# Two-layer sequence model with three gated branches, merge and output projection

A Trainium2 kernel in raw Bass, and a series of changes to it. Each change is traced through the code, then its result is given.

Each of two layers normalises the input, runs four head trips that feed three branches, then merges the branches over twelve trips and adds an output projection over four trips. SyncE streams weight blocks into a ring of three `raw` buffers, GpSimd splits each into a high part `whi` and a remainder `wlo`, and TensorE multiplies them by equally split activations into the PSUM buffers `dense`, `m01` and `m23`. ScalarE and VectorE empty PSUM and do the activations, scans and elementwise work in shared SBUF slots, and branch results pass through DRAM. The five engines run their own programs and are ordered only by semaphores: each `Event` counts increments, and `at` turns phase, layer and index into the threshold that a wait uses.

## The inputs

The reference program's inputs, by name, type and shape:

~~~text
x: float32 [1, 1024, 1024]
norm_g: float32 [2, 1024]
w_in: float32 [2, 1024, 5896]
conv_w: float32 [2, 4, 1024]
conv_b: float32 [2, 1024]
hgrn_lb: float32 [2, 512]
hgrn_norm_g: float32 [2, 128]
attn_sinks: float32 [2, 8]
mlstm_gate_b: float32 [2, 8]
mlstm_norm_g: float32 [2, 512]
w_mg: float32 [2, 1024, 3072]
b_mg: float32 [2, 3072]
w_br: float32 [2, 3, 512, 1024]
w_out: float32 [2, 1024, 1024]
final_g: float32 [1024]
~~~

## The kernel

This version passes the check below. Parts that the changes do not touch are left out, as marked.

~~~python
from contextlib import ExitStack
import numpy as np
import concourse.bass as bass
from concourse import mybir
F32 = mybir.dt.float32
F32R = mybir.dt.float32r
I32 = mybir.dt.int32
ALU = mybir.AluOpType
ACT = mybir.ActivationFunctionType
AX = mybir.AxisListType.X
P = 128
DEPTH = 2
D = 1024
T = 1024
KB = D // P
NT = T // P
HALF = 512
HEADS = 4
BR = 512
CHUNK = 64
EPS = 1e-6
TINY = 1e-30
NEG = -1e30
SCALE = float(P) ** -0.5
SCALE_B = float(CHUNK) ** -0.5
THETA = 500000.0
LEVELS = 7
AQ, AF, AI, AZ, BQ, BK, BV, BZ = 0, 512, 1024, 1536, 2048, 2560, 2688, 2816
CQ, CK, CV, CIF, CO, CZ = 3328, 3840, 4352, 4864, 4872, 5384
RING = 3
BEHIND = (2, 2, 3)
C_ID, C_ONE, C_ROT, C_NEG, C_LVL = 0, 128, 256, 384, 512
C_COS = C_LVL + 64 * LEVELS
C_SIN = C_COS + T
C_END = C_SIN + T
R_CW, R_CB, R_LB, R_CG, R_AG, R_NG, R_FG, R_END = 0, 64, 80, 88, 96, 98, 114, 122
PHASES = {"pro": 1, "head": 4, "mid": 1, "branch": 3, "merge": 12, "join": 1, "out": 4}
OWN = {"pool": {"pro": 3, "head": 11, "merge": 3, "out": 2},
       "act": {"pro": 4, "head": 7},
       "dve": {"pro": 17, "head": 100, "merge": 2}}
class Event:
    def __init__(self, sem, first, per, by):
        self.sem, self.first, self.per, self.by = sem, first, per, by
        self.layer = sum(per.get(p, 0) * n for p, n in PHASES.items())
    def at(self, here, k):
        phase, layer, index = here
        before = 0
        for p, n in PHASES.items():
            if p == phase:
                break
            before += self.per.get(p, 0) * n
        value = layer * (self.layer * self.by) + (self.first + (before + k) * self.by)
        if self.per.get(phase, 0) and not (isinstance(index, int) and index == 0):
            value = value + index * (self.per[phase] * self.by)
        return self.sem, value
def constants():
    c = np.zeros((P, C_END), np.float32)
    k = np.arange(P)
# ... lines 59 to 88 left out
def tiles(ap):
    return ap.rearrange("p (t c) -> p t c", c=P)
def build(nc, x, norm_g, w_in, conv_w, conv_b, hgrn_lb, hgrn_norm_g, attn_sinks, mlstm_gate_b,
          mlstm_norm_g, w_mg, b_mg, w_br, w_out, final_g, consts, dups, out):
    ctx = ExitStack()
    with ctx:
        base = [-(-nc.sbuf_base // 64) * 64]
        def place(name, cols, dt=F32, at=None):
            t = nc.alloc_sbuf_tensor_at(name, [P, cols], dt, offset=base[0] if at is None else at)
            if at is None:
                base[0] += -(-cols // 8) * 32
            return t[:, :]
# ... lines 101 to 128 left out
        def S(n):
            return slots[:, n, :]
        aq, ak, avt, cq, ck, cvt, bq, z0, z1, z2 = (S(n) for n in range(10))
        ast, cst_v = avt, cvt
        W = [S(10 + n) for n in range(9)]
# ... lines 134 to 140 left out
        psum = ctx.enter_context(nc.psum_tensor("psum", [P, 8 * HALF], F32))
# ... lines 142 to 144 left out
        x_d = nc.dram_tensor("x_feature_major", [KB, P, T], F32, kind="Internal").ap()
        u_d = nc.dram_tensor("branch_outputs", [3, HEADS, P, T], F32, kind="Internal").ap()
        row_d = nc.dram_tensor("gate_rows", [5, HEADS, T], F32, kind="Internal").ap()
        dec_d = nc.dram_tensor("decay_rows", [1, HEADS * NT], F32, kind="Internal").ap()
        def event(name, first=0, by=1, **per):
            return Event(ctx.enter_context(nc.semaphore(name)), first, per, by)
        landed = [event(f"w_landed{s}", by=16, pro=1, head=(4, 4, 3)[s], merge=1, out=(1, 1, 0)[s]) for s in range(RING)]
        split = event("w_split", first=1, pro=3, head=11, merge=3, out=2)
        block_done = event("block_done", first=1, pro=3, head=11, merge=3, out=2)
        emptied = [event("dense0_emptied", pro=2, head=6, merge=1, out=1),
                   event("dense1_emptied", pro=1, head=5, merge=1, out=1)]
        setup_in = event("setup_landed", by=16)
        setup_t = event("setup_transposed")
        setup_c = event("setup_copied")
        x_in = [event("x_landed0", by=16), event("x_landed1", by=16)]
        x_t = event("x_transposed")
        x_c = event("x_copied")
# ... lines 162 to 171 left out
        k_rot = event("k_duplicated", pro=4)
        k_cos = event("k_duplicate_read", pro=4)
        kd_done = event("keys_ready", pro=2)
        v_copied = event("v_copied", pro=1)
        v_t = event("v_transposed", pro=1)
        v_tok = event("v_by_token", pro=1)
        v_sh = event("v_shifted", by=16, pro=2)
        if_copied = event("gate_rows_copied", pro=1)
        f_moved = event("f_rows_moved", by=16, pro=1)
        r_abs = event("f_abs", pro=1)
        r_scan = event("rows_scanned", pro=1)
        r_sums = event("row_sums_ready", pro=1)
        r_inter = event("inter_rows", pro=1)
# ... lines 185 to 196 left out
        b_d = event("b_shifted", head=4)
        b_e = event("b_exp", head=4)
        b_p = event("b_probs", head=4)
        b_pt = event("b_probs_transposed", head=4)
        b_ptc = event("b_probs_copied", head=4)
        b_o = event("b_out", head=4)
        b_done = event("b_done", head=1)
        b_st = event("b_stored", by=16, head=1)
        a_q = event("a_q", head=1)
        a_sig = event("a_sigmoid", head=1)
        a_f = event("a_f", head=1)
        a_ln = event("a_log_f", head=1)
        a_v = event("a_v_copied", head=1)
        a_vt = event("a_v_transposed", head=1)
# ... lines 211 to 226 left out
        a_o = event("a_out", head=1)
        a_oc = event("a_out_copied", head=1)
        a_sq = event("a_squared", head=1)
        a_ss = event("a_sum", head=1)
        a_rs = event("a_rstd", head=1)
        a_z = event("a_gate", head=1)
        a_done = event("a_done", head=1)
        a_stored = event("a_stored", by=16, head=1)
        c_qc = event("c_q_bias", head=1)
        c_kc = event("c_k_bias", head=1)
        c_qt = event("c_q_convolved", head=1)
        c_q = event("c_q", head=1)
        c_k = event("c_k", head=1)
        c_v = event("c_v_copied", head=1)
# ... lines 241 to 258 left out
        c_h = event("c_h", head=1)
        c_sq = event("c_squared", head=1)
        c_ss = event("c_sum", head=1)
        c_rs = event("c_rstd", head=1)
        c_zo = event("c_output_gate", head=1)
        c_zz = event("c_gate", head=1)
        c_done = event("c_done", head=1)
        c_stored = event("c_stored", by=16, head=1)
        cleared = event("merge_cleared", head=0, mid=1)
        u_in = event("u_landed", by=16, branch=1)
        u_hi = event("u_hi_ready", branch=4)
        u_lo = event("u_lo_ready", branch=4)
        g_sig = event("g_sigmoid", merge=2)
        br_done = event("branch_products", merge=1)
        br_taken = event("branch_taken", merge=2)
        m_hi = event("merged_hi", join=KB)
        m_lo = event("merged_lo", join=KB)
        xo_in = [event("x_old_landed0", by=16, out=1), event("x_old_landed1", by=16, out=1)]
        x_dst = event("x_stored", by=16, pro=1)
        fin = event("final_step")
        fin_t = event("final_transposed")
# ... lines 280 to 282 left out
        passed = ctx.enter_context(nc.semaphore("waits_passed"))
        own = {}
        for name, per in OWN.items():
            own[name] = event(name + "_step", **per)
        block = ctx.enter_context(nc.Block())
        def once(ev, k):
            return ev.sem, ev.first + k * ev.by
        def last(ev, k=0):
            return ev.sem, ev.first + (DEPTH * ev.layer + k) * ev.by
        def plain(eng):
            eng.sem_inc(passed, 1)
        def layers(eng, pro, head, mid, branch, merge, join, outs, calm=False):
            with eng.Fori(0, DEPTH, 1) as layer:
                pro(("pro", layer, 0), layer)
                if calm:
                    plain(eng)
                with eng.Fori(0, 2, 1) as g:
                    with eng.Fori(0, 2, 1) as j:
                        i = g * 2 + j
                        head(("head", layer, i), layer, i, g)
                mid(("mid", layer, 0), layer)
                if calm:
                    plain(eng)
                with eng.Fori(0, 3, 1) as b:
                    branch(("branch", layer, b), ("merge", layer, b * 4), b)
                    if calm:
                        plain(eng)
                    with eng.Fori(0, 4, 1) as d:
                        merge(("merge", layer, b * 4 + d), layer, b, d)
                join(("join", layer, 0), layer)
                if calm:
                    plain(eng)
                with eng.Fori(0, 4, 1) as e:
                    outs(("out", layer, e), layer, e)
        def nothing(*_):
            pass
        @block.sync
        def _(sp):
            def load(here, j, src):
                sp.wait_ge(*split.at(here, j - BEHIND[min(j, 2)] + 1))
                s = j % RING
                sp.dma_start(raw[s].rearrange("p (k n) -> p k n", k=src.shape[1]), src).then_inc(landed[s].sem, 16)
            def cols(w, layer, c0, n=P):
                return w[bass.ds(layer, 1), :, bass.ds(c0, n)].rearrange("l (k p) n -> p (l k) n", p=P)
            def pro(here, layer):
                for j, c0 in enumerate((BK, BV, CIF)):
                    load(here, j, cols(w_in, layer, c0))
            def head(here, layer, i, g):
                for j, c0 in enumerate((BQ, BZ, AQ, AF, AI, CQ, CK, CV, AZ, CO, CZ)):
                    load(here, j, cols(w_in, layer, i * P + c0))
            def merge(here, layer, b, d):
                for j in range(2):
                    load(here, j, cols(w_mg, layer, b * D + d * 256 + j * P))
                src = w_br[bass.ds(layer, 1), bass.ds(b, 1), :, bass.ds(d * 256, 256)]
                load(here, 2, src.rearrange("l b (k p) n -> p (l b k) n", p=P))
            def outs(here, layer, e):
                for j in range(2):
                    load(here, j, cols(w_out, layer, e * 256 + j * P))
            layers(sp, pro, head, nothing, nothing, merge, nothing, outs)
        @block.gpsimd
        def _(pool):
            pool.sem_inc(split.sem, 1)
            step = own["pool"]
            def halve(here, j):
                s = j % RING
                pool.wait_ge(*landed[s].at(here, j // RING + 1))
                pool.wait_ge(*block_done.at(here, j - BEHIND[min(j, 2)] + 1))
                plain(pool)
                pool.tensor_copy(whi[s], raw[s]).then_inc(step.sem, 1)
                pool.wait_ge(*step.at(here, j + 1))
                pool.tensor_tensor(wlo[s], raw[s], whi[s].bitcast(F32), ALU.subtract).then_inc(split.sem, 1)
            def body(n):
                def run(here, *rest):
                    for j in range(n):
                        halve(here, j)
                return run
            layers(pool, body(3), body(11), nothing, nothing, body(3), nothing, body(2))
        @block.tensor
        def _(pe):
            def transposes(src, dst, n0=0, n1=NT):
                for n in range(n0, n1):
                    ins = pe.transpose(dst[:, (n - n0) * P:(n - n0 + 1) * P], src[:, n * P:(n + 1) * P], ident)
                return ins
            def project(here, j, kk, hi, lo, dst, w0=0, step=P):
                s = j % RING
                for half in range(2):
                    t = slice(half * HALF, (half + 1) * HALF)
                    n = 0
                    for k in range(kk):
                        w = slice(k * step + w0, k * step + w0 + P)
                        for ww, xx in ((whi[s], hi), (wlo[s], hi), (whi[s], lo)):
                            ins = pe.matmul(dst[:, t], ww[:, w], xx[:, k, t], start=(n == 0), stop=(n == 3 * kk - 1))
                            n += 1
                return ins
            def wait_block(here, j, d, k):
                pe.wait_ge(*split.at(here, j + 1))
                pe.wait_ge(*emptied[d].at(here, k))
            pe.wait_ge(*once(setup_in, 12))
            pe.transpose(m01[:, 0:R_END], W[8][0:R_END, 0:P], ident[0:R_END, 0:R_END])
            pe.transpose(m01[:, 128:128 + DEPTH * 24], W[8][0:DEPTH * 24, P:2 * P], ident[0:DEPTH * 24, 0:DEPTH * 24]).then_inc(setup_t.sem, 1)
            for n in range(NT):
                pe.wait_ge(*once(x_in[n % 2], n // 2 + 1))
                if n >= 2:
                    pe.wait_ge(*once(x_c, n - 1))
                dst = dense[n % 2]
                src = W[n % 2]
                for k in range(KB):
                    ins = pe.transpose(dst[:, k * P:(k + 1) * P], src[:, k * P:(k + 1) * P], ident)
                ins.then_inc(x_t.sem, 1)
            pe.wait_ge(*once(x_c, NT))
            pe.sem_inc(block_done.sem, 1)
            def pro(here, layer):
                pe.wait_ge(*sq_sum.at(here, 8))
                for half in range(2):
                    ins = pe.matmul(m01[:, half * HALF:(half + 1) * HALF], ones, W[0][:, half * HALF:(half + 1) * HALF], start=True, stop=True)
                ins.then_inc(ssq.sem, 1)
                pe.wait_ge(*h_lo.at(here, 8))
                wait_block(here, 0, 0, 0)
                project(here, 0, KB, hhi, hlo, dense[0]).then_inc(block_done.sem, 1)
                wait_block(here, 1, 1, 0)
                project(here, 1, KB, hhi, hlo, dense[1]).then_inc(block_done.sem, 1)
                pe.wait_ge(*k_copied.at(here, 1))
                pe.wait_ge(*dup_in.at(here, 1))
                for g in range(2):
                    for r in range(2):
                        if g:
                            pe.wait_ge(*k_cos.at(here, r + 1))
                        dst = (m01, m23)[r]
                        for half in range(2):
                            ins = pe.matmul(dst[:, half * HALF:(half + 1) * HALF], z2[:, (2 * r + g) * P:(2 * r + g + 1) * P],
                                            W[0][:, half * HALF:(half + 1) * HALF], start=True, stop=True)
                        ins.then_inc(k_rot.sem, 1)
                wait_block(here, 2, 0, 1)
                project(here, 2, KB, hhi, hlo, dense[0]).then_inc(block_done.sem, 1)
                pe.wait_ge(*v_copied.at(here, 1))
                pe.wait_ge(*k_cos.at(here, 4))
                transposes(W[2], m01).then_inc(v_t.sem, 1)
                pe.wait_ge(*r_in.at(here, 3))
                plain(pe)
                pe.transpose(mb[2][:, 0:32], z0[0:32, 0:P], ident[0:32, 0:32])
                pe.transpose(mb[2][:, 32:64], z0[0:32, P:2 * P], ident[0:32, 0:32]).then_inc(r_t.sem, 1)
            def head(here, layer, i, g):
                def dense_block(j):
                    wait_block(here, j, j % 2, j // 2)
                    project(here, j, KB, hhi, hlo, dense[j % 2]).then_inc(block_done.sem, 1)
                def level(n):
                    h = 64 >> n
# ... lines 430 to 442 left out
                pe.wait_ge(*b_q.at(here, 1))
                pe.wait_ge(*c_done.at(here, 0))
                for half in range(2):
                    t = slice(half * HALF, (half + 1) * HALF)
# ... lines 447 to 478 left out
                pe.wait_ge(*a_v.at(here, 1))
                pe.wait_ge(*b_done.at(here, 1))
                transposes(avt, m01).then_inc(a_vt.sem, 1)
                pe.wait_ge(*a_k.at(here, 1))
# ... lines 483 to 552 left out
                ins.then_inc(c_ss.sem, 1)
            def merge(here, layer, b, d):
                for j in range(2):
                    wait_block(here, j, j, 0)
                    project(here, j, KB, hhi, hlo, dense[j]).then_inc(block_done.sem, 1)
                pe.wait_ge(*split.at(here, 3))
                pe.wait_ge(*u_lo.at(("branch", layer, b), 4))
                pe.wait_ge(*br_taken.at(here, 0))
                project(here, 2, 4, uhi, ulo, m01, 0, 256).then_inc(br_done.sem, 1)
                project(here, 2, 4, uhi, ulo, m23, P, 256).then_inc(block_done.sem, 1)
            def join(here, layer):
                pe.wait_ge(*m_lo.at(here, KB))
            def outs(here, layer, e):
                for j in range(2):
                    wait_block(here, j, j, 0)
                    project(here, j, KB, hhi, hlo, dense[j]).then_inc(block_done.sem, 1)
            layers(pe, pro, head, nothing, nothing, merge, join, outs, True)
            pe.wait_ge(*once(fin, 8))
# ... lines 571 to 578 left out
                    ins = pe.transpose(dense[n % 2][:, k * P:(k + 1) * P], xs[:, k, n * P:(n + 1) * P], ident)
                ins.then_inc(fin_t.sem, 1)
        @block.scalar
        def _(act):
            step = own["act"]
            LNEXP = "natural_log_exp_and_others"
            rows = W[8]
            loads = [
                (cst, consts),
                (rows[R_CW:R_CW + 64, 0:P], conv_w.rearrange("l w (j c) -> (l w j) c", c=P)),
                (rows[R_CB:R_CB + 16, 0:P], conv_b.rearrange("l (j c) -> (l j) c", c=P)),
                (rows[R_LB:R_LB + 8, 0:P], hgrn_lb.rearrange("l (j c) -> (l j) c", c=P)),
                (rows[R_CG:R_CG + 8, 0:P], mlstm_norm_g.rearrange("l (j c) -> (l j) c", c=P)),
# ... lines 592 to 599 left out
            for dst, src in loads:
                act.dma_start(dst, src).then_inc(setup_in.sem, 16)
            act.preload_act_table_set(LNEXP)
            act.wait_ge(*once(setup_c, 4))
# ... lines 604 to 609 left out
            def pro(here, layer):
                n = [0]
                def mine():
                    n[0] += 1
                    act.wait_ge(*step.at(here, n[0]))
                act.wait_ge(*x_ready.at(here, 0))
                act.dma_start(x_d.rearrange("k p t -> p k t"), xs).then_inc(x_dst.sem, 16)
                act.dma_start(z2[:, 0:4 * P], dups).then_inc(dup_in.sem, 16)
                for k in range(KB):
                    if k >= 2:
                        act.wait_ge(*sq_sum.at(here, k - 1))
                    act.activation(W[1 + k % 2], xs[:, k, :], ACT.Square).then_inc(sq.sem, 1)
                act.preload_act_table_set(LNEXP)
                act.wait_ge(*ssq.at(here, 1))
                act.activation(W[3], m01, ACT.Ln, bias=EPS, scale=1.0 / D).then_inc(step.sem, 1)
                mine()
                act.activation(W[3], W[3], ACT.Exp, scale=-0.5).then_inc(rstd.sem, 1)
                for k in range(KB):
                    act.wait_ge(*hn.at(here, k + 1))
                    act.activation(hhi[:, k, :], W[4 + k % 2], ACT.Copy).then_inc(h_hi.sem, 1)
                act.wait_ge(*h_lo.at(here, 8))
                act.wait_ge(*block_done.at(here, 1))
                act.activation(W[0], dense[0], ACT.Copy).then_inc(k_copied.sem, 1)
                act.wait_ge(*k_copied.at(here, 1))
                act.sem_inc(emptied[0].sem, 1)
                act.wait_ge(*block_done.at(here, 2))
                act.activation(W[2], dense[1], ACT.Copy).then_inc(v_copied.sem, 1)
                act.wait_ge(*v_copied.at(here, 1))
                act.sem_inc(emptied[1].sem, 1)
                act.wait_ge(*v_t.at(here, 1))
                act.activation(vtok, m01, ACT.Copy).then_inc(v_tok.sem, 1)
                act.wait_ge(*v_tok.at(here, 1))
                act.dma_start(vsh[0:64, 0:7 * P], vtok[64:128, 0:7 * P]).then_inc(v_sh.sem, 16)
                act.dma_start(vsh[64:128, 0:7 * P], vtok[0:64, P:8 * P]).then_inc(v_sh.sem, 16)
                act.wait_ge(*if_copied.at(here, 1))
                act.dma_start(W[4][0:4, :], W[3][4:8, :]).then_inc(f_moved.sem, 16)
                act.wait_ge(*f_moved.at(here, 1))
                act.activation(W[5][0:4, :], W[4][0:4, :], ACT.Abs).then_inc(step.sem, 1)
                mine()
                act.activation(W[5][0:4, :], W[5][0:4, :], ACT.Exp, scale=-1.0).then_inc(step.sem, 1)
                mine()
                act.activation(W[5][0:4, :], W[5][0:4, :], ACT.Ln, bias=1.0).then_inc(r_abs.sem, 1)
                act.wait_ge(*r_sums.at(here, 1))
                act.activation(W[6][0:4, :], W[6][0:4, :], ACT.Exp).then_inc(r_inter.sem, 1)
                act.activation(W[7][0:4, :], W[7][0:4, :], ACT.Exp, scale=-1.0).then_inc(step.sem, 1)
                mine()
                act.activation(W[5][0:4, :], W[5][0:4, :], ACT.Exp).then_inc(r_exp.sem, 1)
                act.wait_ge(*r_exp.at(here, 1))
                act.wait_ge(*r_dec.at(here, 1))
                for kind, src in enumerate((W[8], W[6], W[7], W[3], W[5])):
                    act.dma_start(row_d[kind], src[0:4, :]).then_inc(r_out.sem, 16)
                act.dma_start(dec_d.rearrange("o (h t) -> (o h) t", h=HEADS), small[0:4, 0:NT]).then_inc(r_out.sem, 16)
                act.wait_ge(*r_out.at(here, 6))
                act.wait_ge(*x_dst.at(here, 1))
                for kind in (3, 4):
                    act.dma_start(z0[0:32, (kind - 3) * P:(kind - 2) * P],
                                  row_d[kind].rearrange("h (t c) -> (h t) c", c=P)).then_inc(r_in.sem, 16)
                act.dma_start(dec, dec_d.partition_broadcast(P)).then_inc(r_in.sem, 16)
            def head(here, layer, i, g):
                n = [0]
                def mine():
                    n[0] += 1
                    act.wait_ge(*step.at(here, n[0]))
                def empty(j, ev, dst, func, **kw):
                    act.wait_ge(*block_done.at(here, j + 1))
                    act.activation(dst, dense[j % 2], func, **kw).then_inc(ev.sem, 1)
                def emptied_by(ev, j):
                    act.wait_ge(*ev.at(here, 1))
                    act.sem_inc(emptied[j % 2].sem, 1)
# ... lines 679 to 704 left out
                def decay(m):
                    act.wait_ge(*a_diff.at(here, m + 1))
                    act.activation(W[2 + m % 3], W[2 + m % 3], ACT.Exp).then_inc(a_e.sem, 1)
                def tap(j, ev, dst, col):
                    act.wait_ge(*block_done.at(here, j + 1))
                    act.wait_ge(*c_done.at(here, 0))
                    act.wait_ge(*hp_done.at(here, 1))
                    act.activation(dst, dense[j % 2], ACT.Identity, bias=hp[:, col + 8:col + 9], scale=hp[:, col + 6:col + 7]).then_inc(ev.sem, 1)
# ... lines 713 to 750 left out
                act.activation(W[0], W[0], ACT.Exp).then_inc(c_dm.sem, 1)
                act.wait_ge(*a_done.at(here, 1))
                act.dma_start(u_d[0, bass.ds(i, 1)].rearrange("o p t -> p (o t)"), W[8]).then_inc(a_stored.sem, 16)
                empty(10, c_zz, z2, ACT.Silu)
                emptied_by(c_zz, 10)
# ... lines 756 to 767 left out
                act.activation(W[3], W[3], ACT.Exp, scale=-0.5).then_inc(c_rs.sem, 1)
                act.wait_ge(*c_done.at(here, 1))
                act.dma_start(u_d[2, bass.ds(i, 1)].rearrange("o p t -> p (o t)"), W[8]).then_inc(c_stored.sem, 16)
                assert n[0] == OWN["act"]["head"], n
            def branch(here, merging, b):
                act.wait_ge(*a_stored.at(here, 0))
                act.wait_ge(*b_st.at(here, 0))
                act.wait_ge(*c_stored.at(here, 0))
                act.wait_ge(*block_done.at(merging, 0))
                act.wait_ge(*u_lo.at(here, 0))
                act.dma_start(us, u_d[bass.ds(b, 1)].rearrange("b k p t -> p (b k) t")).then_inc(u_in.sem, 16)
                act.wait_ge(*u_in.at(here, 1))
                for k in range(4):
                    act.activation(uhi[:, k, :], us[:, k, :], ACT.Copy).then_inc(u_hi.sem, 1)
            def merge(here, layer, b, d):
                for j in range(2):
                    act.wait_ge(*block_done.at(here, j + 1))
                    act.wait_ge(*br_taken.at(here, 0))
                    act.activation(ga[j], dense[j], ACT.Sigmoid, bias=bmg[:, bass.ds(layer * 24 + b * 8 + d * 2 + j, 1)]).then_inc(g_sig.sem, 1)
                    act.wait_ge(*g_sig.at(here, j + 1))
                    act.sem_inc(emptied[j].sem, 1)
            def join(here, layer):
                act.wait_ge(*br_taken.at(here, 0))
                for k in range(KB):
                    act.activation(hhi[:, k, :], mg[:, k, :], ACT.Copy).then_inc(m_hi.sem, 1)
            def outs(here, layer, e):
                for j in range(2):
                    act.wait_ge(*emptied[j].at(here, 0))
                    act.dma_start(S(8 + j), x_d[bass.ds(e * 2 + j, 1)].rearrange("k p t -> p (k t)")).then_inc(xo_in[j].sem, 16)
            layers(act, pro, head, nothing, branch, merge, join, outs)
# ... lines 798 to 815 left out
            act.wait_ge(*once(y_out[1], 4))
            act.wait_ge(*last(a_stored))
            act.wait_ge(*last(b_st))
            act.wait_ge(*last(c_stored))
        @block.vector
        def _(dve):
            step = own["dve"]
            def counted(here):
                n = [0]
                def link(ins):
                    n[0] += 1
                    ins.then_inc(step.sem, 1)
                    dve.wait_ge(*step.at(here, n[0]))
                return n, link
            def tally(phase, n):
                assert n[0] == OWN["dve"][phase], (phase, n)
            def told(here, ins, ev, k):
                ins.then_inc(ev.sem, 1)
                dve.wait_ge(*ev.at(here, k))
            dve.wait_ge(*once(setup_t, 1))
            dve.tensor_copy(prm, m01[:, 0:R_END]).then_inc(setup_c.sem, 1)
            dve.tensor_copy(bmg, m01[:, 128:128 + DEPTH * 24]).then_inc(setup_c.sem, 1)
            dve.wait_ge(*once(setup_c, 2))
            dve.tensor_tensor(small[:, 0:4], prm[:, R_LB:R_LB + 4], prm[:, R_LB + 4:R_LB + 8], ALU.max).then_inc(setup_c.sem, 1)
            dve.wait_ge(*once(setup_c, 3))
            lb3 = prm[:, R_LB:R_LB + 8].rearrange("p (l h) -> p l h", l=2)
            mx3 = small[:, 0:4].unsqueeze(1).to_broadcast([P, 2, 4])
            dve.tensor_tensor(small[:, 16:24].rearrange("p (l h) -> p l h", l=2), lb3, mx3, ALU.subtract).then_inc(setup_c.sem, 1)
            dve.wait_ge(*once(setup_c, 5))
            e0, e1 = prm[:, R_LB:R_LB + 4], prm[:, R_LB + 4:R_LB + 8]
            k = [5]
            def then(ins):
                k[0] += 1
                ins.then_inc(setup_c.sem, 1)
                dve.wait_ge(*once(setup_c, k[0]))
# ... lines 851 to 865 left out
            def pro(here, layer):
                n, link = counted(here)
                plain(dve)
                link(dve.tensor_copy(ng, prm[:, bass.ds(layer * KB + R_NG, KB)]))
                for k in range(KB):
                    dve.wait_ge(*sq.at(here, k + 1))
                    if k == 0:
                        ins = dve.tensor_copy(W[0], W[1])
                    else:
                        ins = dve.tensor_tensor(W[0], W[0], W[1 + k % 2], ALU.add)
                    told(here, ins, sq_sum, k + 1)
                dve.wait_ge(*rstd.at(here, 1))
                for k in range(KB):
                    if k >= 2:
                        dve.wait_ge(*h_hi.at(here, k - 1))
                        dve.wait_ge(*h_lo.at(here, k - 1))
                    ins = dve.scalar_tensor_tensor(W[4 + k % 2], xs[:, k, :], ng[:, k:k + 1], W[3], ALU.mult, ALU.mult)
                    told(here, ins, hn, k + 1)
                    if k:
                        lo(here, k - 1)
                lo(here, KB - 1)
                for g in range(2):
                    dve.wait_ge(*k_rot.at(here, 2 * g + 1))
                    told(here, dve.tensor_tensor(kd[g], m01, cos, ALU.mult), k_cos, 2 * g + 1)
                    dve.wait_ge(*k_rot.at(here, 2 * g + 2))
                    told(here, dve.tensor_tensor(W[1], m23, sin, ALU.mult), k_cos, 2 * g + 2)
                    told(here, dve.tensor_tensor(kd[g], kd[g], W[1], ALU.add), kd_done, g + 1)
                dve.wait_ge(*block_done.at(here, 3))
                told(here, dve.tensor_scalar(W[3][0:8, :], dense[0][0:8, :], gb[0:8, bass.ds(layer, 1)], None, ALU.add), if_copied, 1)
                dve.sem_inc(emptied[0].sem, 1)
                dve.wait_ge(*f_moved.at(here, 1))
                f, lf, cum, m, a, ig, wend = W[4][0:4, :], W[6][0:4, :], W[1][0:4, :], W[7][0:4, :], W[8][0:4, :], W[3][0:4, :], W[5][0:4, :]
                link(dve.tensor_scalar(lf, f, 0.0, None, ALU.min))
                dve.wait_ge(*r_abs.at(here, 1))
                link(dve.tensor_tensor(lf, lf, wend, ALU.subtract))
                link(dve.tensor_tensor_scan(m, lf, ig, 0.0, ALU.add, ALU.max))
                for t in range(NT):
                    c = slice(t * P, (t + 1) * P)
                    link(dve.tensor_tensor_scan(cum[:, c], ones[0:4, :], lf[:, c], 0.0, ALU.mult, ALU.add))
                link(dve.tensor_tensor(a, cum, m, ALU.subtract))
                link(dve.tensor_tensor(ig, ig, cum, ALU.subtract))
                link(dve.tensor_tensor(tiles(wend), tiles(ig), tiles(a)[:, :, P - 1:P].to_broadcast([4, NT, P]), ALU.add))
                link(dve.tensor_copy(lf[:, 0:P], a[:, 0:P]))
                told(here, dve.tensor_tensor(tiles(lf)[:, 1:NT, :], tiles(a)[:, 1:NT, :],
                                             tiles(m)[:, 0:NT - 1, P - 1:P].to_broadcast([4, NT - 1, P]), ALU.add), r_sums, 1)
                dve.wait_ge(*r_inter.at(here, 1))
                told(here, dve.tensor_copy(small[0:4, 0:NT], tiles(lf)[:, :, P - 1]), r_dec, 1)
                dve.wait_ge(*r_t.at(here, 1))
                link(dve.tensor_copy(bcol, mb[2][:, 0:32]))
                told(here, dve.tensor_copy(wcol, mb[2][:, 32:64]), r_col, 1)
                tally("pro", n)
            def lo(here, k):
                dve.wait_ge(*h_hi.at(here, k + 1))
                dve.tensor_tensor(hlo[:, k, :], W[4 + k % 2], hhi[:, k, :].bitcast(F32), ALU.subtract).then_inc(h_lo.sem, 1)
            def head(here, layer, i, g):
                n, link = counted(here)
                dve.wait_ge(*c_done.at(here, 0))
                for w in range(4):
                    plain(dve)
# ... lines 925 to 935 left out
                told(here, dve.tensor_scalar(hp[:, 11:12], hp[:, 10:11], -1.0, 1.0, ALU.mult, ALU.add), hp_done, 1)
                dve.wait_ge(*v_sh.at(("head", layer, 0), 0))
                plain(dve)
                link(dve.tensor_copy(W[6], slots[:, bass.ds(g + 19, 1), :].rearrange("p o t -> p (o t)")))
                for src, dst, m in ((vtok, W[4], NT), (vsh, W[5], NT - 1)):
                    for h in range(2):
                        v = src.rearrange("p (t g c) -> p g t c", g=2, c=CHUNK)[:, bass.ds(g, 1), 0:m, :].rearrange("p o t c -> p (o t) c")
                        plain(dve)
                        link(dve.tensor_copy(dst.rearrange("p (t g c) -> p t g c", g=2, c=CHUNK)[:, 0:m, h, :], v))
                dve.wait_ge(*b_rope.at(here, 1))
                link(dve.tensor_tensor(W[7], m01, sin, ALU.mult))
                link(dve.tensor_tensor(bq, bq, cos, ALU.mult))
                told(here, dve.tensor_tensor(bq, bq, W[7], ALU.add), b_qr, 1)
                sc_mx, sc_d, sc_e, sc_s, sc_r = (small[:, 16 * m:16 * m + 16] for m in range(5))
# ... lines 950 to 971 left out
                dve.wait_ge(*b_z.at(here, 1))
                dve.wait_ge(*c_stored.at(here, 0))
                for q in range(4):
                    dve.wait_ge(*b_o.at(here, q + 1))
# ... lines 976 to 1018 left out
                def taken(m):
                    h = 64 >> m
                    dve.wait_ge(*a_lv.at(here, m + 1))
                    o = tiles(W[6]).rearrange("p t (b e) -> p t b e", e=2 * h)[:, :, :, h:2 * h]
                    mask = cst[:, C_LVL + 64 * m:C_LVL + 64 * m + 64].bitcast(I32).rearrange("p (b r) -> p b r", r=h)
                    mask = mask.unsqueeze(1).to_broadcast([P, NT, 64 // h, h])
                    data = mb[m % 2].rearrange("p (t b r) -> p t b r", t=NT, r=h)
                    plain(dve)
                    told(here, dve.copy_predicated(o, mask, data), a_pr, m + 1)
                def taps(j, ev, dst, col, out_ev):
                    dve.wait_ge(*ev.at(here, 1))
                    src = dense[j % 2]
                    for w in (2, 1, 0):
                        d = 3 - w
                        ins = dve.scalar_tensor_tensor(dst[:, d:T], src[:, 0:T - d], hp[:, 2 * w + col:2 * w + col + 1], dst[:, d:T], ALU.mult, ALU.add)
                        if w == 0 and out_ev is not None:
                            told(here, ins, out_ev, 1)
                        elif w == 0:
                            ins.then_inc(emptied[j % 2].sem, 1)
                            dve.wait_ge(*emptied[j % 2].at(here, j // 2 + 1))
                        else:
                            link(ins)
                    if out_ev is not None:
                        dve.sem_inc(emptied[j % 2].sem, 1)
# ... lines 1043 to 1092 left out
                dve.wait_ge(*a_z.at(here, 1))
                dve.wait_ge(*b_st.at(here, 1))
                link(dve.scalar_tensor_tensor(W[8], W[4], hp[:, 12:13], W[3], ALU.mult, ALU.mult))
                told(here, dve.tensor_tensor(W[8], W[8], z0, ALU.mult), a_done, 1)
# ... lines 1097 to 1101 left out
                dve.wait_ge(*c_s.at(here, 1))
                for h in range(2):
                    t = slice(h * HALF, (h + 1) * HALF)
                    told(here, dve.scalar_tensor_tensor(W[0][:, t], m23[:, t], SCALE, W[0][:, t], ALU.mult, ALU.mult), c_sc, h + 1)
                dve.wait_ge(*c_u.at(here, 1))
                link(dve.memset(nst[:, 0:1], 0.0))
                plain(dve)
                link(dve.tensor_copy(small[:, 0:NT], dec[:, bass.ds(i * NT, NT)]))
                for t in range(1, NT):
                    c, before = slice(t * P, (t + 1) * P), slice((t - 1) * P, t * P)
                    if t == 1:
                        link(dve.tensor_copy(nst[:, 1:2], m23[:, 0:1]))
                        ins = dve.tensor_copy(cst_v[:, c], m01[:, before])
# ... lines 1115 to 1126 left out
                dve.wait_ge(*c_o.at(here, 1))
                dve.wait_ge(*a_stored.at(here, 1))
                told(here, dve.tensor_tensor(W[8], m23, W[3], ALU.mult), c_h, 1)
                dve.wait_ge(*c_rs.at(here, 1))
# ... lines 1131 to 1135 left out
                tally("head", n)
            def mid(here, layer):
                dve.wait_ge(*c_stored.at(here, 0))
                dve.memset(slots[:, 12:20, :], 0.0).then_inc(cleared.sem, 1)
                dve.wait_ge(*cleared.at(("branch", layer, 0), 0))
            def branch(here, merging, b):
                for k in range(4):
                    dve.wait_ge(*u_hi.at(here, k + 1))
                    dve.tensor_tensor(ulo[:, k, :], us[:, k, :], uhi[:, k, :].bitcast(F32), ALU.subtract).then_inc(u_lo.sem, 1)
            def merge(here, layer, b, d):
                n, link = counted(here)
                for j in range(2):
                    dve.wait_ge(*g_sig.at(here, j + 1))
                    if j == 0:
                        dve.wait_ge(*br_done.at(here, 1))
                    else:
                        dve.wait_ge(*block_done.at(here, 3))
                    link(dve.tensor_tensor(gt, ga[j], (m01, m23)[j], ALU.mult))
                    dst = slots[:, bass.ds(d * 2 + (12 + j), 1), :].rearrange("p o t -> p (o t)")
                    told(here, dve.tensor_tensor(dst, dst, gt, ALU.add), br_taken, j + 1)
                tally("merge", n)
            def join(here, layer):
                for k in range(KB):
                    dve.wait_ge(*m_hi.at(here, k + 1))
                    dve.tensor_tensor(hlo[:, k, :], mg[:, k, :], hhi[:, k, :].bitcast(F32), ALU.subtract).then_inc(m_lo.sem, 1)
            def outs(here, layer, e):
                for j in range(2):
                    dve.wait_ge(*block_done.at(here, j + 1))
                    dve.wait_ge(*xo_in[j].at(here, 1))
                    dst = slots[:, bass.ds(e * 2 + j, 1), :].rearrange("p o t -> p (o t)")
                    told(here, dve.tensor_tensor(dst, dense[j], S(8 + j), ALU.add), x_ready, j + 1)
                    dve.sem_inc(emptied[j].sem, 1)
            layers(dve, pro, head, mid, branch, merge, join, outs, True)
            for k in range(KB):
                dve.wait_ge(*last(sq, k + 1))
                if k == 0:
                    ins = dve.tensor_copy(W[0], W[1])
                else:
                    ins = dve.tensor_tensor(W[0], W[0], W[1 + k % 2], ALU.add)
# ... lines 1175 to 1179 left out
_INS = ["x", "norm_g", "w_in", "conv_w", "conv_b", "hgrn_lb", "hgrn_norm_g", "attn_sinks", "mlstm_gate_b",
        "mlstm_norm_g", "w_mg", "b_mg", "w_br", "w_out", "final_g"]
def kernel(**inputs):
    import concourse.bacc as bacc
    from concourse.bass_utils import run_bass_kernel_spmd
    nc = bacc.Bacc("TRN2", target_bir_lowering=False, num_devices=1)
    table, dups = constants()
    arrays = {f"in_{n}": np.ascontiguousarray(inputs[n]) for n in _INS} | {"in_consts": table, "in_dups": dups}
    args = {n[3:]: nc.dram_tensor(n, a.shape, mybir.dt.from_np(a.dtype), kind="ExternalInput").ap() for n, a in arrays.items()}
    args["out"] = nc.dram_tensor("out_0", (1, T, D), F32, kind="ExternalOutput").ap()
    build(nc, **args)
    return run_bass_kernel_spmd(nc, [arrays], core_ids=[0]).results[0]["out_0"]
~~~

## The check

Each version is built for the chip and then run in the instruction-level simulator with its race detector on. The run must end, and the outputs must be finite and agree with the reference within bounds. A version can fail by a data race (a PSUM bank conflict among them), a semaphore race, a deadlock, NaN or inf, wrong values, a read of memory that it has not written, or a refusal by the build. The simulator fills memory that was never written with NaN and refuses most reads of bytes that still belong to an earlier tile.

## Change 1, to the kernel above

~~~diff
--- before.py
+++ after.py
@@ -895,9 +895,9 @@
                 dve.sem_inc(emptied[0].sem, 1)
                 dve.wait_ge(*f_moved.at(here, 1))
                 f, lf, cum, m, a, ig, wend = W[4][0:4, :], W[6][0:4, :], W[1][0:4, :], W[7][0:4, :], W[8][0:4, :], W[3][0:4, :], W[5][0:4, :]
-                link(dve.tensor_scalar(lf, f, 0.0, None, ALU.min))
+                link(dve.tensor_scalar(f, f, 0.0, None, ALU.min))
                 dve.wait_ge(*r_abs.at(here, 1))
-                link(dve.tensor_tensor(lf, lf, wend, ALU.subtract))
+                link(dve.tensor_tensor(lf, f, wend, ALU.subtract))
                 link(dve.tensor_tensor_scan(m, lf, ig, 0.0, ALU.add, ALU.max))
                 for t in range(NT):
                     c = slice(t * P, (t + 1) * P)
~~~

The clamp of the forget-gate rows at zero is now written back into f (W[4]) instead of into lf (W[6]), and the subtraction that follows reads f and writes lf. Two things are to be checked: whether ScalarE's Abs read of W[4][0:4, :] is ordered before the clamp's write to f, and whether lf is completely written by the subtraction before tensor_tensor_scan reads it.

One DMA per layer fills `W[4][0:4, :]` and raises `f_moved` by 16. ScalarE waits on `f_moved.at(here, 1)` and then runs `act.activation(W[5][0:4, :], W[4][0:4, :], ACT.Abs)`. VectorE waits on the same threshold and then runs the clamp. Before the edit both instructions only read `W[4]`, so their order did not matter. Now the clamp writes it.

VectorE's wait on ScalarE's chain is `dve.wait_ge(*r_abs.at(here, 1))`. `r_abs` is raised by the Ln that follows Abs and Exp, but that wait stands after the clamp. In the other direction, ScalarE goes from the `f_moved` wait straight to Abs. Neither engine waits for the other, so the Abs read of `W[4]` and the clamp's write are unordered. If the clamp goes first, a positive gate value becomes 0 before Abs sees it.

For `lf`, the subtraction writes all 4 rows by 1024 columns, and `link` waits on its `step` count before the scan starts. That place holds. The race on `W[4]` stands.

Verdict: it fails with a data race.

Result: the version failed with a data race.

~~~text
RaceCondition: Single-core race (core 0)
READ(slots_60) without proper synchronization with prior op WRITE(slots_60) which is DVE instruction #54, but this READ is only synchronized with DVE instructions through #53.
Prior Instruction I-3286 : DVE TensorScalarPtr wait:S[f_rows_moved]>=R[DVE_tmp_3283] out=[dt.float32@slots_60_set+14336:[[23552, 4], [1, 1024]]] in=[dt.float32@slots_60_set+14336:[[23552, 4], [1, 1024]], 0] op0=AluOpType.min reverse0=False op1=AluOpType.bypass reverse1=False apply_transpose=False is_tensor_scalar_addr=False is_scalar_tensor_tensor=False is_tensor_tensor_scan=False negate_second_output=False  update:S[dve_step]++1
[cut]
~~~

## Change 2, to the kernel above

This one passes the check and is taken as given; a later change starts from it.

~~~diff
--- before.py
+++ after.py
@@ -286,9 +286,12 @@
             own[name] = event(name + "_step", **per)
         block = ctx.enter_context(nc.Block())
         def once(ev, k):
-            return ev.sem, ev.first + k * ev.by
+            return ev.sem, (ev.first + k) * ev.by
         def last(ev, k=0):
-            return ev.sem, ev.first + (DEPTH * ev.layer + k) * ev.by
+            return ev.sem, (ev.first + DEPTH * ev.layer + k) * ev.by
+        def begin(eng, *events):
+            for ev in events:
+                eng.sem_inc(ev.sem, ev.first * ev.by)
         def plain(eng):
             eng.sem_inc(passed, 1)
         def layers(eng, pro, head, mid, branch, merge, join, outs, calm=False):
~~~

## Change 3, on top of change 2

~~~diff
--- before.py
+++ after.py
@@ -49,7 +49,8 @@
             if p == phase:
                 break
             before += self.per.get(p, 0) * n
-        value = layer * (self.layer * self.by) + (self.first + (before + k) * self.by)
+        assert self.first + before + k > 0, "a wait against a register's value stays positive"
+        value = layer * (self.layer * self.by) + (self.first + before + k) * self.by
         if self.per.get(phase, 0) and not (isinstance(index, int) and index == 0):
             value = value + index * (self.per[phase] * self.by)
         return self.sem, value
@@ -149,10 +150,10 @@
         def event(name, first=0, by=1, **per):
             return Event(ctx.enter_context(nc.semaphore(name)), first, per, by)
         landed = [event(f"w_landed{s}", by=16, pro=1, head=(4, 4, 3)[s], merge=1, out=(1, 1, 0)[s]) for s in range(RING)]
-        split = event("w_split", first=1, pro=3, head=11, merge=3, out=2)
-        block_done = event("block_done", first=1, pro=3, head=11, merge=3, out=2)
-        emptied = [event("dense0_emptied", pro=2, head=6, merge=1, out=1),
-                   event("dense1_emptied", pro=1, head=5, merge=1, out=1)]
+        split = event("w_split", first=2, pro=3, head=11, merge=3, out=2)
+        block_done = event("block_done", first=2, pro=3, head=11, merge=3, out=2)
+        emptied = [event("dense0_emptied", first=1, pro=2, head=6, merge=1, out=1),
+                   event("dense1_emptied", first=1, pro=1, head=5, merge=1, out=1)]
         setup_in = event("setup_landed", by=16)
         setup_t = event("setup_transposed")
         setup_c = event("setup_copied")
@@ -175,7 +176,7 @@
         v_copied = event("v_copied", pro=1)
         v_t = event("v_transposed", pro=1)
         v_tok = event("v_by_token", pro=1)
-        v_sh = event("v_shifted", by=16, pro=2)
+        v_sh = event("v_shifted", first=1, by=16, pro=2)
         if_copied = event("gate_rows_copied", pro=1)
         f_moved = event("f_rows_moved", by=16, pro=1)
         r_abs = event("f_abs", pro=1)
@@ -200,8 +201,8 @@
         b_pt = event("b_probs_transposed", head=4)
         b_ptc = event("b_probs_copied", head=4)
         b_o = event("b_out", head=4)
-        b_done = event("b_done", head=1)
-        b_st = event("b_stored", by=16, head=1)
+        b_done = event("b_done", first=1, head=1)
+        b_st = event("b_stored", first=1, by=16, head=1)
         a_q = event("a_q", head=1)
         a_sig = event("a_sigmoid", head=1)
         a_f = event("a_f", head=1)
@@ -230,8 +231,8 @@
         a_ss = event("a_sum", head=1)
         a_rs = event("a_rstd", head=1)
         a_z = event("a_gate", head=1)
-        a_done = event("a_done", head=1)
-        a_stored = event("a_stored", by=16, head=1)
+        a_done = event("a_done", first=1, head=1)
+        a_stored = event("a_stored", first=1, by=16, head=1)
         c_qc = event("c_q_bias", head=1)
         c_kc = event("c_k_bias", head=1)
         c_qt = event("c_q_convolved", head=1)
@@ -262,15 +263,15 @@
         c_rs = event("c_rstd", head=1)
         c_zo = event("c_output_gate", head=1)
         c_zz = event("c_gate", head=1)
-        c_done = event("c_done", head=1)
-        c_stored = event("c_stored", by=16, head=1)
+        c_done = event("c_done", first=1, head=1)
+        c_stored = event("c_stored", first=1, by=16, head=1)
         cleared = event("merge_cleared", head=0, mid=1)
         u_in = event("u_landed", by=16, branch=1)
         u_hi = event("u_hi_ready", branch=4)
-        u_lo = event("u_lo_ready", branch=4)
+        u_lo = event("u_lo_ready", first=1, branch=4)
         g_sig = event("g_sigmoid", merge=2)
         br_done = event("branch_products", merge=1)
-        br_taken = event("branch_taken", merge=2)
+        br_taken = event("branch_taken", first=1, merge=2)
         m_hi = event("merged_hi", join=KB)
         m_lo = event("merged_lo", join=KB)
         xo_in = [event("x_old_landed0", by=16, out=1), event("x_old_landed1", by=16, out=1)]
@@ -344,7 +345,7 @@
             layers(sp, pro, head, nothing, nothing, merge, nothing, outs)
         @block.gpsimd
         def _(pool):
-            pool.sem_inc(split.sem, 1)
+            begin(pool, split)
             step = own["pool"]
             def halve(here, j):
                 s = j % RING
@@ -380,6 +381,7 @@
             def wait_block(here, j, d, k):
                 pe.wait_ge(*split.at(here, j + 1))
                 pe.wait_ge(*emptied[d].at(here, k))
+            begin(pe, block_done)
             pe.wait_ge(*once(setup_in, 12))
             pe.transpose(m01[:, 0:R_END], W[8][0:R_END, 0:P], ident[0:R_END, 0:R_END])
             pe.transpose(m01[:, 128:128 + DEPTH * 24], W[8][0:DEPTH * 24, P:2 * P], ident[0:DEPTH * 24, 0:DEPTH * 24]).then_inc(setup_t.sem, 1)
@@ -393,7 +395,6 @@
                     ins = pe.transpose(dst[:, k * P:(k + 1) * P], src[:, k * P:(k + 1) * P], ident)
                 ins.then_inc(x_t.sem, 1)
             pe.wait_ge(*once(x_c, NT))
-            pe.sem_inc(block_done.sem, 1)
             def pro(here, layer):
                 pe.wait_ge(*sq_sum.at(here, 8))
                 for half in range(2):
@@ -585,6 +586,7 @@
         def _(act):
             step = own["act"]
             LNEXP = "natural_log_exp_and_others"
+            begin(act, *emptied, b_st, a_stored, c_stored, v_sh)
             rows = W[8]
             loads = [
                 (cst, consts),
@@ -835,6 +837,7 @@
             def told(here, ins, ev, k):
                 ins.then_inc(ev.sem, 1)
                 dve.wait_ge(*ev.at(here, k))
+            begin(dve, b_done, a_done, c_done, br_taken, u_lo)
             dve.wait_ge(*once(setup_t, 1))
             dve.tensor_copy(prm, m01[:, 0:R_END]).then_inc(setup_c.sem, 1)
             dve.tensor_copy(bmg, m01[:, 128:128 + DEPTH * 24]).then_inc(setup_c.sem, 1)
~~~

Several events get a larger first, begin raises their semaphores at the start of each engine's program, and at scales first by by and asserts a positive count. Two things are to be checked: whether begin raises each changed event exactly once by the amount its waits assume, and whether setup needs no ordering from block_done's former increment after once(x_c, NT), which held back halve.

`begin` issues one `sem_inc` of `ev.first * ev.by` per event. GpSimd raises `split` by 2 and TensorE raises `block_done` by 2. ScalarE raises both `emptied` by 1 and its four DMA events by 16. VectorE raises its five events by 1. `at` adds `(self.first + before + k) * self.by`, so the same amount enters each threshold. For `v_sh`, 16 plus two DMAs of 16 is 48, and the head wait asks (1 + 2 + 0) * 16 = 48. `last(a_stored)` asks (1 + 8) * 16 = 144, which is 16 plus eight stores. The former increments of `split` and `block_done` are removed, so each offset counts once.

In the first `pro`, `halve` used to wait for `block_done` at 0, 1, 1; it now waits for 1, 2, 2, all met by the start value 2. `halve` reads `raw[s]` behind `landed[s]` and writes `whi[s]` and `wlo[s]`. TensorE's setup works on `W[8]`, `W[n % 2]`, `ident`, `m01` and `dense`. Its `project` calls still follow `once(x_c, NT)` in its own stream, and in `pro` `wait_block` holds each for its split block. Early halving therefore leaves setup undisturbed.

Verdict: it passes the check.

Result: the version passed the check.

## Change 4, on top of change 3

~~~diff
--- before.py
+++ after.py
@@ -49,8 +49,7 @@
             if p == phase:
                 break
             before += self.per.get(p, 0) * n
-        assert self.first + before + k > 0, "a wait against a register's value stays positive"
-        value = layer * (self.layer * self.by) + (self.first + before + k) * self.by
+        value = layer * (self.layer * self.by) + (self.first + (before + k) * self.by)
         if self.per.get(phase, 0) and not (isinstance(index, int) and index == 0):
             value = value + index * (self.per[phase] * self.by)
         return self.sem, value
~~~

Event.at goes back to adding first unscaled by by, and its assertion of a positive count is removed; begin, once and last keep the scaled form. Two things are to be checked: whether at's thresholds for v_sh, b_st, a_stored and c_stored are met only when the awaited DMA has fully landed, and whether every count that at returns stays positive without the assertion.

`a_stored` has `first=1`, `by=16`. ScalarE's `begin` raises it by `ev.first * ev.by` = 16, and the first store of `W[8]` into `u_d[0, ...]` brings it to 32. VectorE's `dve.wait_ge(*a_stored.at(here, 1))` in layer 0, head 0, now computes 0 + (1 + (0 + 1) * 16) = 17. That lies between 16 and 32. The Trainium skill's "DMA: Bandwidth & Descriptors" says that a DMA's up to 16 engines finish independently and that only the full 16 means all data landed.

At 17 a single increment has arrived. VectorE then runs `dve.tensor_tensor(W[8], m23, W[3], ALU.mult)` while other engines may still be reading `W[8]` for the store. The other three events have the same shift: the head wait on `v_sh` becomes 1 + 2 * 16 = 33, where two landed DMAs make 48.

As for positive counts, `split` and `block_done` reach down to 2 - 1 = 1 at `k` = -1, and the events with `first=1` give at least 1 at `k` = 0. That place holds without the assertion, but `a_stored` can be passed in the middle of a store.

Verdict: it fails with a semaphore race.

Result: the version failed with a semaphore race.

~~~text
SemaphoreRace: DVE (I-4437) waits for semaphore $186 a_stored >= 17, which can be met part-way through Activation (I-2832) (incremented it to 32): on hardware the wait may pass before all of it has landed.
~~~
